# A change to a kernel

A Trainium2 kernel in raw Bass. Each change is traced through the code before it is run; then its result is given, and at the end why.

## The inputs

From the reference program:

~~~python
D_MODEL = 1024
BATCH = 1
SEQ = 512
DEPTH = 1
D_CONV = D_MODEL
CONV_WIDTH = 3
HEAD_DIM = 64
N_HEADS = D_MODEL // HEAD_DIM
N_KV_HEADS = N_HEADS // 8
GROUP = N_HEADS // N_KV_HEADS
WINDOW = 128
BLOCK = 128
N_BUCKETS = 32
MAX_DISTANCE = 128
D_FF = 4 * D_MODEL
EPS = 1e-6
NEG_INF = -1e30
Q_COLS = N_HEADS * HEAD_DIM
KV_COLS = N_KV_HEADS * HEAD_DIM
IN_COLS = 3 * D_CONV + Q_COLS + 2 * KV_COLS + 2 * D_MODEL
SPLITS = (D_CONV, 2 * D_CONV, 3 * D_CONV,
          3 * D_CONV + Q_COLS,
          3 * D_CONV + Q_COLS + KV_COLS,
          3 * D_CONV + Q_COLS + 2 * KV_COLS,
          3 * D_CONV + Q_COLS + 2 * KV_COLS + D_MODEL)
kernel_name = "hybrid_conv_swa_gated_block"
_drawn_inputs = setup_inputs
def setup_inputs(seed: int = 0) -> dict:
    key = jax.random.key(seed)
    ks = jax.random.split(key, 14)
    f32 = jnp.float32
    nrm = lambda k, shape, scale: jax.random.normal(k, shape, f32) * scale
    return {
        "x": nrm(ks[0], (BATCH, SEQ, D_MODEL), 1.0),
        "attn_norm_g": 1.0 + nrm(ks[1], (DEPTH, D_MODEL), 0.05),
        "w_in": nrm(ks[2], (DEPTH, D_MODEL, IN_COLS), D_MODEL ** -0.5),
        "conv_w": nrm(ks[3], (DEPTH, CONV_WIDTH, D_CONV), CONV_WIDTH ** -0.5),
        "w_conv_out": nrm(ks[4], (DEPTH, D_CONV, D_MODEL), D_CONV ** -0.5),
        "attn_sinks": nrm(ks[5], (DEPTH, N_HEADS), 0.5),
        "rel_bias": nrm(ks[6], (N_BUCKETS, N_HEADS), 0.5),
        "w_attn_out": nrm(ks[7], (DEPTH, Q_COLS, D_MODEL), Q_COLS ** -0.5),
        "w_o": nrm(ks[8], (DEPTH, D_MODEL, D_MODEL), D_MODEL ** -0.5),
        "mlp_norm_g": 1.0 + nrm(ks[9], (DEPTH, D_MODEL), 0.05),
        "w_up": nrm(ks[10], (DEPTH, D_MODEL, D_FF), D_MODEL ** -0.5),
        "w_down": nrm(ks[11], (DEPTH, D_FF, D_MODEL), D_FF ** -0.5),
        "final_norm_g": 1.0 + nrm(ks[12], (D_MODEL,), 0.05),
    }
def setup_inputs(seed=0):
    import zlib
    import numpy as np
    out = dict(_drawn_inputs(seed))
    spreads = {}
    factors = {'attn_sinks': 8.0}
    for name, (base, spread) in spreads.items():
        noise = np.random.default_rng([zlib.crc32(name.encode()), seed]).standard_normal(out[name].shape)
        drawn = base * np.exp(spread * noise) if base else spread * noise
        out[name] = __import__('jax').numpy.asarray(drawn.astype(out[name].dtype))
    for name, factor in factors.items():
        out[name] = (out[name] * factor).astype(out[name].dtype)
    return out
~~~

## The kernel

This version passes the check below. Parts that the changes do not touch are left out, as marked.

~~~python
from contextlib import ExitStack
import numpy as np
import concourse.bass as bass
from concourse import mybir
F32 = mybir.dt.float32
F32R = mybir.dt.float32r
ALU = mybir.AluOpType
ACT = mybir.ActivationFunctionType
P = 128
D = 1024
T = 512
KT = D // P
TB = T // P
HEADS, KV, HD = 16, 2, 64
# ... lines 15 to 18 left out
SCALE = HD ** -0.5
# ... lines 20 to 27 left out
STAGES = 12
# ... lines 29 to 82 left out
class Pass:
    def __init__(self, reg, first, end):
        self.reg, self.first, self.end = reg, first, end
def at(f, x, step, it):
    if isinstance(it, int):
        return f(x + step * it)
    v = [f(x + step * i) for i in range(it.first, it.end)]
    slope = v[1] - v[0]
    assert all(b - a == slope for a, b in zip(v, v[1:]))
    return it.reg * slope + (v[0] - slope * it.first)
def keys_of(n):
    return ((1,), P) if isinstance(n, int) and n == 0 else ((0, 1), 0)
def index(it):
    return it if isinstance(it, int) else it.reg
def first_of(it):
    return it if isinstance(it, int) else it.first
def build(nc, x, attn_norm_g, w_in, conv_w, w_conv_out, attn_sinks, rel_bias, w_attn_out, w_o,
          mlp_norm_g, w_up, w_down, final_norm_g, out):
    ctx = ExitStack()
    with ctx:
        base = -(-nc.sbuf_base // 64) * 64
        top = [base]
        def place(name, shape, dt=F32, offset=None):
            size = 4 * int(np.prod(shape[1:]))
            if offset is None:
                offset = top[0]
                top[0] = -(-(offset + size) // 64) * 64
            return nc.alloc_sbuf_tensor_at(name, shape, dt, offset=offset)
# ... lines 111 to 115 left out
        h = place("h", [P, 2, KT, T], F32R)
        qa_at = top[0]
        qa = place("qa", [P, KT, T])
        y = place("y", [P, KT, T])
        ao = place("ao", [P, 4, T], offset=qa_at + 4 * KT * T)
        one_at = top[0]
        bias = place("bias", [P, HEADS, 2 * P])
        qs = place("qs", [P, KT, 2, P], F32R)
        khi = place("khi", [P, KV, T], F32R)
        vnat = place("vnat", [P, TB, KV * HD])
        xn = place("xn", [P, TB, D], offset=one_at)
        mixed = place("mixed", [P, KT, T], offset=one_at)
        hid = place("hid", [P, KT, T], offset=one_at)
        res = place("res", [P, TB, D], offset=one_at + 4 * KT * T)
        top[0] = max(top[0], one_at + 4 * 2 * KT * T)
        two_at = top[0]
        klo = place("klo", [P, KV, T], F32R)
# ... lines 133 to 135 left out
        pv_low = place("pv_low", [HD, T])
        slot_at = [two_at + 2 * KT * T * i for i in range(3)]
        s_hi_tile = [place(f"s_hi_tile{i}", [P, 4, 2 * P], F32R, offset=o) for i, o in enumerate(slot_at)]
        s_lo_tile = [place(f"s_lo_tile{i}", [P, 4, 2 * P], F32R, offset=o + 2 * 4 * 4 * P) for i, o in enumerate(slot_at)]
        top[0] = max(top[0], two_at + 4 * 2 * KT * T)
        raw += [place(f"raw{i}", [P, 1024], offset=two_at + 6 * KT * T + 4 * 1024 * (i - 4)) for i in range(4, 6)]
        ta_at = top[0]
        ta = place("ta", [P, 2, T])
        tz_at = top[0]
        tz = place("tz", [P, 2, T + 2])
        ty_at = top[0]
        ty = place("ty", [P, 2, T])
        rbc = place("rbc", [P, TB, P], offset=ty_at + 4 * T)
        zc11, zc12, zc22 = (place(n, [P, 4, 2 * P], offset=o) for n, o in
                            (("zc11", ta_at), ("zc12", tz_at), ("zc22", ty_at)))
        b2_sum, b1_sum = (place(n, [P, 4, 2 * P], offset=two_at + 6 * KT * T + o) for n, o in
                          (("b2_sum", 0), ("b1_sum", KT * T)))
        m2_sum, m1_sum = (place(n, [P, 4, 2 * P], offset=o) for n, o in (("m2_sum", ta_at), ("m1_sum", tz_at)))
        gfin = place("gfin", [P, D], offset=ty_at)
# ... lines 155 to 160 left out
        home_raw = [place(f"home_raw{i}", [P, 2048], offset=o) for i, o in enumerate(home_at)]
        home_lo = [place(f"home_lo{i}", [P, 2048], F32R, offset=o) for i, o in enumerate(home_at)]
        high = [place(f"high{i}", [P, 2048], F32R, offset=o) for i, o in enumerate(high_at)]
        h2_at = [h_at, h_at + BUF, qa_at + 2 * BUF, qa_at + 3 * BUF, h_at + 2 * BUF, two[3], h_at + 3 * BUF]
        h2_hi = [place(f"h2_hi{i}", [P, 4, 2 * P], F32R, offset=o) for i, o in enumerate(h2_at)]
        h2_lo = [place(f"h2_lo{i}", [P, 4, 2 * P], F32R, offset=o + BUF // 2) for i, o in enumerate(h2_at)]
        h2_sum = [place(f"h2_sum{i}", [P, 4, 2 * P], offset=o + BUF // 2) for i, o in enumerate(h2_at)]
        h2_a11, h2_a12, h2_a21, h2_a22 = (place(n, [P, 4, 2 * P], offset=o) for n, o in (
            ("h2_a11", h2_at[M5]), ("h2_a12", h2_at[M3]), ("h2_a21", h2_at[M7]), ("h2_a22", h2_at[N4] + BUF // 2)))
        hs_at = [qa_at + 2 * BUF, qa_at + 3 * BUF, two[3], two_at + 4 * KV * T + 4 * 8 * 2 * P]
        hs_hi = [place(f"hs_hi{i}", [P, 4, 2 * P], F32R, offset=o) for i, o in enumerate(hs_at)]
        hs_lo = [place(f"hs_lo{i}", [P, 4, 2 * P], F32R, offset=o + BUF // 2) for i, o in enumerate(hs_at)]
        hs_sum = [place(f"hs_sum{i}", [P, 4, 2 * P], offset=o + BUF // 2) for i, o in enumerate(hs_at)]
        hs_part = place("hs_part", [P, 4, 2 * P], offset=hs_at[0])
        g_hi, g_lo = (place(n, [P, 4, 2 * P], F32R, offset=ring[2] + o) for n, o in (("g_hi", 0), ("g_lo", BUF // 2)))
        ident = place("ident", [P, P])
        pcol = place("pcol", [P, 5 * KT])
        rbt = place("rbt", [HEADS, BUCKETS])
        rrow_at = top[0]
        prow = place("prow", [5 * KT, P])
        ext = place("ext", [HEADS, 3 * P])
        rrow = place("rrow", [P, T], offset=rrow_at)
# ... lines 183 to 188 stand in the diff
        ss3 = place("ss3", [P, 2, TB])
        rms3 = place("rms3", [P, 3, TB])
        top_m = place("top_m", [P, 2, 4])
        neg_m = place("neg_m", [P, 2, 4])
        snk_d = place("snk_d", [P, 2, 4])
        den = place("den", [P, 2, 4])
        tot = place("tot", [P, 2, 4])
        rec = place("rec", [P, 2, 4])
        g1, g2 = 0, KT
        bias_rows = nc.dram_tensor("bias_rows", (HEADS, 3 * P), F32)
        h_sums = nc.dram_tensor("h_sums", (4, 2, P, 8 * P), F32)
        pair = [ctx.enter_context(nc.psum_tensor(f"pair{i}", [P, 2, T], F32)) for i in range(4)]
        bank = [pair[i // 2][:, i % 2, :] for i in range(8)]
        def region(s, i):
            chain, n2 = ((1, 0), (3, 1), (1, 0))[s] if s < 3 else (0, 1) if is_up(s) else (1, 3)
            return {N2: n2, M5: 2, M3: 2}.get(i, chain)
        B_SC, B_PT, B_PV, B_VT = 2, 4, 6, 7
        def sem(name):
            return ctx.enter_context(nc.semaphore(name))
        x_in = [sem(f"x_in{b}") for b in range(TB)]
        raw_in = [sem(f"raw_in{i}") for i in range(6)]
        rows_in, table_in, bias_out, bias_in, out_done = (
            sem(n) for n in ("rows_in", "table_in", "bias_out", "bias_in", "out_done"))
        res_in = [sem(f"res_in{i}") for i in range(2)]
        hi_ready, lo_ready = sem("hi_ready"), sem("lo_ready")
        half_ready = [sem(f"half_ready{j}") for j in range(2)]
# ... lines 215 to 221 stand in the diff
        qs_hi, qs_ready, vs_hi, vs_ready = sem("qs_hi"), sem("qs_ready"), sem("vs_hi"), sem("vs_ready")
        qk_ready, logits, shift_ready, exp_ready = (sem(n) for n in
                                                    ("qk_ready", "logits", "shift_ready", "exp_ready"))
        tot_ready, rec_ready, p_ready = sem("tot_ready"), sem("rec_ready"), sem("p_ready")
        t_ready, pt_hi, pt_ready, pv_ready, pv_out = (sem(n) for n in
                                                      ("t_ready", "pt_hi", "pt_ready", "pv_ready", "pv_out"))
        low_out = sem("low_out")
        mix_lo, mix_hi, ao_gated = sem("mix_lo"), sem("mix_hi"), sem("ao_gated")
        merge_step, tile_step = sem("merge_step"), [sem(f"tile_step{j}") for j in range(2)]
        gated, ao_copied, sga = sem("gated"), sem("ao_copied"), sem("sga")
        hs_step, hs_split, hs_ready, hs_out = (sem(n) for n in ("hs_step", "hs_split", "hs_ready", "hs_out"))
        hs_in = [sem(f"hs_in{i}") for i in range(4)]
        rt_ready, h2_raw = sem("rt_ready"), sem("h2_raw")
        h2_sums, h2_split, h2_ready = sem("h2_sums"), sem("h2_split"), sem("h2_ready")
        ss2_ready, rr2_step, rbc_ready = sem("ss2_ready"), sem("rr2_step"), sem("rbc_ready")
        rrow_t, rrow_ready = sem("rrow_t"), sem("rrow_ready")
        b11_in, b22_in = sem("b11_in"), sem("b22_in")
        b12_in, b21_in = sem("b12_in"), sem("b21_in")
        m_hi, m_lo, t_sum = sem("m_hi"), sem("m_lo"), sem("t_sum")
        t1_base, t1_in, t3_in = sem("t1_base"), sem("t1_in"), sem("t3_in")
        copied, summed, relu_done = sem("copied"), sem("summed"), sem("relu_done")
        squared, s_sum, s_hi, s_lo = sem("squared"), sem("s_sum"), sem("s_hi"), sem("s_lo")
        prod, drained, gfin_in = sem("prod"), sem("drained"), sem("gfin_in")
        passed = sem("passed")
        root_done, root3_part, root3_done = sem("root_done"), sem("root3_part"), sem("root3_done")
        ss3_ready, fin_step = sem("ss3_ready"), sem("fin_step")
        gained, gained_late = sem("gained"), sem("gained_late")
        out_early, out_late = [sem(f"out_early{b}") for b in range(TB)], sem("out_late")
        def wait(eng, s, value):
            if not isinstance(value, int) or value > 0:
                eng.wait_ge(s, value)
        def wait_apart(eng, s, value):
            wait(eng, s, value)
            if not isinstance(value, int):
# ... lines 256 to 261 stand in the diff
            eng.wait_ge(prod, 14 * s + 2 * i + 2)
        def wait_strip(eng, s):
            eng.wait_ge(half_ready[1], s + 1)
        def weights(s, kh, nh):
            if s < 4:
                w, row, col = (w_conv_out, w_attn_out, w_in, w_o)[s], 0, COL_GA if s == 2 else 0
            elif is_up(s):
                w, row, col = w_up, 0, D * (s // 2 - 2)
            else:
                w, row, col = w_down, KT * (s // 2 - 2), 0
            return w.rearrange("(k p) n -> p k n", p=P)[:, cols(row + 4 * kh, 4), col + 512 * nh:col + 512 * nh + 512]
        def home_rows(home):
            return home_raw[home][:, :].rearrange("p (k n) -> p k n", k=4)
# ... lines 275 to 302 left out
        def _(sp):
            def load_chunk(c, step, it, src):
                its = [it] if isinstance(it, int) else range(it.first, it.end)
# ... lines 306 to 316 left out
            for b in range(TB):
                sp.dma_start(xn[:, b, :], x[b * P:(b + 1) * P, :]).then_inc(x_in[b], 16)
# ... lines 319 to 325 left out
            sp.wait_ge(xt_ready, TB)
            band = bass.AP(bias_rows, 0, [[1, P], [3 * P, HEADS], [1, 2 * P]])
            sp.dma_start(bias[:, :, :], band).then_inc(bias_in, 16)
# ... lines 329 to 340 left out
            def load_sum(k):
                for part, t in enumerate(gate_part(HS[k])):
# ... lines 343 to 389 left out
            sp.dma_start(gfin[:, :], bass.AP(final_norm_g.tensor, 0, [[0, P], [1, D]])).then_inc(gfin_in, 16)
# ... lines 391 to 402 left out
        def _(pool):
            g = nc.gpsimd
            g.memset(ident[:, :], 0.0).then_inc(ident_step, 1)
            g.memset(eps[:, :], EPS).then_inc(ident_step, 1)
            pool.wait_ge(ident_step, 2)
            g.affine_select(out=ident[:, :], in_=ident[:, :], compare_op=ALU.not_equal, fill=1.0, base=0,
                            pattern=[[-1, P]], channel_multiplier=1).then_inc(ident_step, 1)
            pool.wait_ge(x_in[TB - 1], 16)
# ... lines 411 to 423 left out
            for k in range(4):
                pool.wait_ge(hs_ready, k + 1)
                for part, t in enumerate((hs_hi[k], hs_lo[k])):
                    pool.dma_start(h_sums[k, part, :, :], f32(t[:, :, :]).rearrange("p k n -> p (k n)")
                                   ).then_inc(hs_out, 16)
            for s in range(STAGES):
                pool.wait_ge(b12_in, 16 * (s + 1))
                pool.dma_start(home_rows(home_of(s, "T3")), weights(s, 1, 1), accum_op=ALU.add).then_inc(t3_in, 16)
# ... lines 432 to 437 left out
                pool.dma_start(home_rows(home_of(s, "T1")), weights(s, 0, 1), accum_op=ALU.add).then_inc(t1_in, 16)
            def gain(b):
# ... lines 440 to 442 left out
                g.tensor_tensor(r, r, gfin[:, 512 * ch:512 * ch + 512], ALU.mult).then_inc(gained, 1)
# ... lines 444 to 448 left out
        def _(pe):
            mm = nc.tensor.matmul
            def transposed_strip(s, step, it, t, tstep, rhs, hooks={}, k_wait=None,
                                 bank_wait=None, by_chunk=False, swapped=False):
                first = first_of(it)
                w = wgt[weight_slot(s + step * first)][:, :, :].rearrange("p c (k n) -> p c k n", k=KT)
# ... lines 455 to 457 left out
                for q, (j, e) in enumerate(quarters):
                    if e == 0 and t + tstep * first > 0:
                        who = FREES[KINDS[t - 1 + tstep * first]][j]
# ... lines 461 to 466 left out
                    for k in range(4 * e, 4 * e + 4):
# ... lines 468 to 471 left out
                        mm(bank[j][:, :], wh, rhs[:, 0, k, :], start=(k == 0), stop=False)
                        mm(bank[j][:, :], wh, rhs[:, 1, k, :], start=False, stop=False)
                        last = mm(bank[j][:, :], wl, rhs[:, 0, k, :], start=False, stop=(k == KT - 1))
# ... lines 475 to 478 left out
            def scores(n, qd):
# ... lines 480 to 485 left out
                for i in range(4):
                    head = 4 * qd + i
                    acc = bank[B_SC + i // 2][:, 256 * (i % 2) + lo:256 * (i % 2) + 256]
# ... lines 489 to 493 left out
            def transpose_probs(n, qd):
# ... lines 495 to 497 left out
                for kb in kbs:
                    for i in range(4):
                        c = 2 * (i % 2) + i // 2
                        last = nc.tensor.transpose(bank[B_PT + kb][:, c * P:(c + 1) * P],
                                                   pr[:, qd % 2, i, kb * P:(kb + 1) * P], ident[:, :])
                    last.then_inc(t_ready, 2 // len(kbs))
            def values(n, qd):
                wait(pe, pt_ready, 8 * n + (2 * qd + 2))
                if qd == 0:
                    wait(pe, vs_ready, n + 1)
                wait(pe, pv_out, 4 * n + qd)
                kg = qd // 2
                steps = [(kb, part) for kb in keys_of(n)[0] for part in range(2)]
                for e, (kb, part) in enumerate(steps):
                    last = mm(bank[B_PV][:, :], vs[:, kb, kg, :, :].rearrange("p a d -> p (a d)"), pt[:, part, kb, :],
# ... lines 513 to 519 stand in the diff
            pe.wait_ge(ident_step, 3)
            idle_transposes(28)
# ... lines 522 to 528 stand in the diff
                if b == 0:
                    pe.wait_ge(rows_in, 16 * 3)
                    nc.tensor.transpose(bank[KT - 1][:, T - 5 * KT:T], prow[:, :], ident[0:5 * KT, 0:5 * KT]
                                        ).then_inc(par_t, 1)
# ... lines 533 to 539 stand in the diff
                for b in range(TB):
                    last = nc.tensor.transpose(bank[B_VT][:, b * P:(b + 1) * P], ty[:, 1, b * P:(b + 1) * P],
                                               ident[:, :])
                last.then_inc(vt_done, 1)
            with pe.Fori(0, 2) as i:
                it = Pass(i, 0, 2)
                transposed_strip(S_Q, 2, it, 1, 2, h)
                transposed_strip(S_Q + 1, 2, it, 2, 2, h)
            value_transposes()
            def mixer_block(n, it, before):
                def on(f, m, qd):
                    return lambda: f(m, qd)
                prev = before is not None
                transposed_strip(S_MIX, 3, it, 5, 3, h, hooks={
                    1: [on(values, before, 2)] if prev else [],
                    2: [on(scores, n, 0)] + ([on(transpose_probs, before, 3)] if prev else [])})
                transposed_strip(S_MIX + 1, 3, it, 6, 3, h, hooks={
                    0: ([on(values, before, 3)] if prev else []) + [on(scores, n, 1)],
# ... lines 558 to 567 left out
            def conv_gate_strips(first):
                for n in (first, first + 1):
# ... lines 570 to 572 left out
            def residual_transposes(i, j, r):
                for k in range(4):
                    for b in range(2):
                        last = nc.tensor.transpose(four(r)[:, k, b * P:(b + 1) * P],
                                                   res[:, 2 * i + b, 512 * j + k * P:512 * j + (k + 1) * P], ident[:, :])
                last.then_inc(rt_ready, 1)
            def row_transposes():
                pe.wait_ge(rbc_ready, 1)
                pe.wait_ge(h2_raw, 12)
                for b in range(TB):
                    last = nc.tensor.transpose(bank[7][:, b * P:(b + 1) * P], rbc[:, b, :], ident[:, :])
# ... lines 584 to 589 left out
            def up_product(s, i, fresh, between=None):
# ... lines 591 to 598 left out
                for kind in range(3):
                    if kind == 0:
# ... lines 601 to 603 left out
                        elif s == 2 and i in HS:
                            pe.wait_ge(hs_in[HS.index(i)], 32)
# ... lines 606 to 624 left out
            def product(s, i, fresh, between=None):
# ... lines 626 to 631 left out
                for at_, (b, kind) in enumerate(order):
# ... lines 633 to 746 left out
        def _(act):
# ... lines 748 to 753 left out
            def hi_chunks(s, step=0, it=0, chunks=(0, 1)):
                s1 = s + step * first_of(it)
                for e in chunks:
                    c, c1 = 2 * s + e, 2 * s1 + e
                    wait(act, raw_in[raw_slot(c1)], at(lambda v: 16 * raw_uses(v), c, 2 * step, it))
                    if e == 0:
                        slot_free(s - 2, step, it)
                    a(wgt[weight_slot(s1)][:, 0, 1024 * e:1024 * e + 1024], raw[raw_slot(c1)][:, :],
                      ACT.Copy).then_inc(hi_ready, 1)
            act.dma_start(prow[0:KT, :], attn_norm_g.rearrange("a (k p) -> (a k) p", p=P)).then_inc(rows_in, 16)
            act.dma_start(prow[KT:2 * KT, :], mlp_norm_g.rearrange("a (k p) -> (a k) p", p=P)).then_inc(rows_in, 16)
            act.dma_start(prow[2 * KT:5 * KT, :], conv_w.rearrange("a t (k p) -> (a t k) p", p=P)).then_inc(rows_in, 16)
            act.wait_ge(ident_step, 2)
# ... lines 767 to 783 stand in the diff
            act.wait_ge(half_ready[1], 1)
            for kg in range(KV):
                for up in range(2):
                    a(khi[HD * up:HD * up + HD, kg, :], bank[1][HD * kg:HD * kg + HD, :], ACT.Copy,
                      scale=SCALE).then_inc(k_hi, 1)
            def sum_high(k):
                act.wait_ge(hs_step, (3, 5, 7, 9)[k])
                a(hs_hi[k][:, :, :], hs_sum[k][:, :, :], ACT.Copy).then_inc(hs_split, 1)
            for m in range(4):
                hi_chunks(S_Q + 1 + m)
                if m:
                    sum_high(m - 1)
                act.wait_ge(half_ready[0], 2 + m)
                a(qa[:, 2 * m, :], bank[0][:, :], ACT.Copy).then_inc(free_act[0], 1)
            sum_high(3)
            def stage_queries(n):
                wait(act, qk_ready, 4 * n)
                act.wait_ge(free_dve[1], frees("D", 1, S_MIX - 1))
                act.wait_ge(free_act[0], frees("A", 0, S_MIX - 1))
                for par in range(2):
                    half = slice(HD * par, HD * par + HD)
                    a(qs[half, :, par, ::-1], qa[half, :, cols(n * P, P)], ACT.Copy).then_inc(qs_hi, 1)
            def stage_values(n):
# ... lines 807 to 811 left out
                a(vs[:, kbs[0]:2, :, 0, :], vnat[:, blocks, :].rearrange("p b (g d) -> p b g d", g=KV),
                  ACT.Copy).then_inc(vs_hi, 1)
            def exponentials(n, qd):
                wait(act, shift_ready, 4 * n + (qd + 1))
                _, lo = keys_of(n)
                for i in range(4):
                    v = pr[:, qd % 2, i, lo:2 * P]
                    a(v, v, ACT.Exp, bias=neg_m[:, qd % 2, i:i + 1], accum_out=den[:, qd % 2, i:i + 1])
                a(snk_d[:, qd % 2, :], snk_d[:, qd % 2, :], ACT.Exp).then_inc(exp_ready, 1)
            def probs_hi(n, qd):
                wait(act, pv_ready, 4 * n + qd)
                kbs, _ = keys_of(n)
                for kb in kbs:
                    wait(act, t_ready, 8 * n + (2 * qd + kb + 1))
                    a(pt[:, 0, kb, :], bank[B_PT + kb][:, :], ACT.Copy).then_inc(pt_hi, 2 // len(kbs))
            def lo_share(n, qd):
                wait(act, pv_ready, 4 * n + (qd + 1))
                a(pv_low[:, :], bank[B_PV][HD:2 * HD, :], ACT.Copy).then_inc(low_out, 1)
            def mixer_block(n, it, before):
                if before is not None:
                    probs_hi(before, 2)
                stage_queries(n)
                hi_chunks(S_MIX + 1, 3, it)
                if before is not None:
                    lo_share(before, 2)
                for j in range(2):
                    act.wait_ge(half_ready[j], at(lambda v: v + 1, 5, 3, it))
                    a(ta[:, j, :], bank[j][:, :], ACT.Copy).then_inc(free_act[j], 1)
                    if j == 0 and before is not None:
                        probs_hi(before, 3)
                hi_chunks(S_MIX + 2, 3, it)
                if before is not None:
                    lo_share(before, 3)
# ... lines 845 to 847 left out
                if before is None:
# ... lines 849 to 859 left out
            def conv_gate_of(n, j):
# ... lines 861 to 865 left out
                dst = mixed[:, 2 * n + j, :] if n < 2 else ta[:, j, :]
                a(dst, bank[j][:, :], ACT.Sigmoid).then_inc(free_act[j], 1)
            def attn_gate_of(at_):
                if at_ < 3:
                    act.wait_ge(summed, 7 + at_)
                    z = (zc11, zc22, zc12)[at_]
# ... lines 872 to 876 left out
            def high_part(s, i):
                n, name = unit(s, i), MOVING[i]
                if name in ("T2", "T4"):
                    act.wait_ge(t_sum, 2 * s + ("T2", "T4").index(name) + 1)
# ... lines 881 to 889 left out
                a(high[n % 2][:, :], home_raw[home_of(s, name)][:, :], ACT.Copy).then_inc(m_hi, 1)
            def s_high(s, i):
                at_ = part_no(s, i)
                if i in (M1, N2, N4):
                    if s == 0:
                        for j in range(2):
                            act.wait_ge(free_dve[j], frees("D", j, S_OUT - 1))
# ... lines 897 to 904 left out
                else:
                    act.wait_ge(s_sum, 4 * PARTED.index(s) + {M7: 1, M6: 2, M5: 3, M3: 4}[i])
# ... lines 907 to 910 left out
                else:
                    wait_used(act, PARTED[(at_ - 3) // 7], (at_ - 3) % 7)
                a(s_hi_tile[slot_of(s, i)][:, :, :], part_source(s, i)[:, :, :], ACT.Copy).then_inc(s_hi, 1)
            def copy_out(s, dst, i, scale=1.0):
                act.wait_ge(prod, 14 * s + 2 * i + 2)
                if s == 0:
                    act.wait_ge(conv1, 6 * TB)
                    for j in range(2):
                        act.wait_ge(free_dve[j], frees("D", j, S_OUT - 1))
# ... lines 920 to 923 left out
                a(dst[:, :, :], four(region(s, i))[:, :, :], ACT.Copy, scale=scale).then_inc(copied, 1)
# ... lines 925 to 970 left out
            a(ao_corner(1, 0), four(region(1, N4))[:, :, :], ACT.Copy).then_inc(ao_copied, 1)
# ... lines 972 to 996 left out
            def raw_corner(at_, dst, j, r):
                act.wait_ge(rt_ready, at_ + 1)
                for k in range(4):
                    a(dst[:, k, :], four(r)[:, k, :], ACT.Copy,
                      scale=pcol[:, g2 + 4 * j + k:g2 + 4 * j + k + 1]).then_inc(h2_raw, 1)
            def h2_high(i):
# ... lines 1003 to 1009 left out
                a(h2_hi[i][:, :, :], src[:, :, :], ACT.Copy).then_inc(h2_split, 1)
            def square_part(n, b, ch, ready):
                act.wait_ge(drained, ready)
                wait(act, ss2_ready, n)
                a(ty[:, 0, :], res[:, b, 512 * ch:512 * ch + 512], ACT.Square,
                  accum_out=ss2[:, ch, b:b + 1]).then_inc(ss2_ready, 1)
            def square(s, at_):
                src, i, j = ((zc11, 0, 0), (zc22, 1, 1), (zc12, 0, 1), (zc11, 1, 0))[at_]
                act.wait_ge(relu_done, 4 * ((s - 4) // 2) + at_ + 1)
                if at_ == 0:
                    act.wait_ge(s_lo, part_no(s - 1, N4) + 1)
                a(a_part(s, i, j), src[:, :, :], ACT.Square).then_inc(squared, 1)
            def sum_squares(b, ch, part):
                a(tz[:, 0, 0:512], res[:, b, 512 * ch:512 * ch + 512], ACT.Square,
                  accum_out=ss3[:, part, b:b + 1]).then_inc(ss3_ready, 1)
# ... lines 1025 to 1048 left out
            for s in range(4, STAGES, 2):
                first = s == 4
                high_part(s, N2)
                if first:
# ... lines 1053 to 1056 left out
                if first:
                    h2_high(M6)
                copy_out(s, zc11, M1)
                if first:
# ... lines 1061 to 1064 left out
                if first:
                    act.wait_ge(rr2_step, 1)
                    a(rr2[:, 0, :], ss2[:, 2, :], ACT.Sqrt, bias=eps[:, :], scale=1.0 / D).then_inc(rr2_step, 1)
                if first:
# ... lines 1069 to 1073 left out
                if first:
                    act.wait_ge(rrow_t, 1)
                    a(rrow[:, :], bank[7], ACT.Copy).then_inc(rrow_ready, 1)
# ... lines 1077 to 1108 left out
            a(rms3[:, 0, :], ss3[:, 0, :], ACT.Identity, bias=eps[:, :], scale=1.0 / D).then_inc(root3_part, 1)
            act.wait_ge(root3_part, 1)
            def root_of(b):
# ... lines 1112 to 1115 left out
                a(rms3[:, 1, b:b + 1], ss3[:, 1, b:b + 1], ACT.Sqrt, bias=rms3[:, 0, b:b + 1],
                  scale=1.0 / D).then_inc(root3_done, 1)
            def scale_early(b):
# ... lines 1119 to 1124 left out
                a(res[:, b, 512 * ch:512 * ch + 512], res[:, b, 512 * ch:512 * ch + 512], ACT.Copy,
                  scale=rms3[:, 2, b:b + 1]).then_inc(out_early[b], 1)
# ... lines 1127 to 1131 left out
            root_of(3)
            scale_early(3)
            act.wait_ge(out_early[3], 1)
            act.dma_start(out[3 * P:TB * P, 512:D], res[:, 3, 512:D]).then_inc(out_done, 16)
        @block.vector
        def _(dve):
            v = nc.vector
            def lo_chunks(s, step=0, it=0, chunks=(0, 1)):
                s1 = s + step * first_of(it)
                for e in chunks:
                    wait(dve, hi_ready, at(lambda w: 2 * w + e + 1, s, step, it))
                    w = wgt[weight_slot(s1)]
# ... lines 1144 to 1149 stand in the diff
                v.tensor_scalar(xn[:, b, :], xn[:, b, :], rms[:, 1, b:b + 1], None, ALU.mult).then_inc(xn_ready, 1)
                if b == 0:
# ... lines 1152 to 1163 stand in the diff
                dve.wait_ge(k_hi, 2 * kg + 2)
                for up in range(2):
                    i = v.scalar_tensor_tensor(out=klo[HD * up:HD * up + HD, kg, :], in0=bank[1][src, :],
                                               scalar=SCALE, in1=f32(khi[src, kg, :]), op0=ALU.mult,
                                               op1=ALU.subtract)
            i.then_inc(free_dve[1], 1)
            def h_part(part, i, j):
                return f32(four_of(h[:, part, :, :], i, j))
            def step_done(n):
                dve.wait_ge(hs_step, n)
            def h_s3():
                v.tensor_tensor(hs_part[:, :, :], h_part(0, 0, 0), h_part(0, 1, 0), ALU.subtract).then_inc(hs_step, 1)
                v.tensor_tensor(hs_sum[0][:, :, :], h_part(1, 0, 0), h_part(1, 1, 0), ALU.subtract).then_inc(hs_step, 1)
                step_done(2)
                v.tensor_tensor(hs_sum[0][:, :, :], hs_part[:, :, :], hs_sum[0][:, :, :], ALU.add).then_inc(hs_step, 1)
            def h_s2():
                step_done(3)
                v.scalar_tensor_tensor(out=hs_sum[1][:, :, :], in0=h_part(0, 1, 1), scalar=-1.0, in1=hs_sum[0][:, :, :],
                                       op0=ALU.mult, op1=ALU.subtract).then_inc(hs_step, 1)
                step_done(4)
                v.tensor_tensor(hs_sum[1][:, :, :], hs_sum[1][:, :, :], h_part(1, 1, 1), ALU.subtract).then_inc(hs_step, 1)
            def h_s1():
                step_done(5)
                v.tensor_tensor(hs_sum[2][:, :, :], h_part(0, 0, 0), hs_sum[1][:, :, :], ALU.add).then_inc(hs_step, 1)
                step_done(6)
                v.tensor_tensor(hs_sum[2][:, :, :], hs_sum[2][:, :, :], h_part(1, 0, 0), ALU.add).then_inc(hs_step, 1)
            def h_s4():
                step_done(5)
                v.tensor_tensor(hs_sum[3][:, :, :], h_part(0, 0, 1), hs_sum[1][:, :, :], ALU.add).then_inc(hs_step, 1)
                step_done(8)
                v.tensor_tensor(hs_sum[3][:, :, :], hs_sum[3][:, :, :], h_part(1, 0, 1), ALU.add).then_inc(hs_step, 1)
            def sum_low(k):
                dve.wait_ge(hs_split, k + 1)
                v.tensor_tensor(hs_lo[k][:, :, :], hs_sum[k][:, :, :], f32(hs_hi[k][:, :, :]), ALU.subtract
                                ).then_inc(hs_ready, 1)
            def query_tile(m):
                dve.wait_ge(half_ready[1], 2 + m)
                v.tensor_copy(qa[:, 2 * m + 1, :], bank[1][:, :]).then_inc(free_dve[1], 1)
# ... lines 1202 to 1218 left out
            v.tensor_copy(vnat[:, :, :], bank[B_VT][:, :].rearrange("p (b n) -> p b n", b=TB)).then_inc(v_ready, 1)
            def stage_queries(n):
                for par in range(2):
                    half, other = slice(HD * par, HD * par + HD), slice(HD - HD * par, 2 * HD - HD * par)
                    wait(dve, qs_hi, 2 * n + (par + 1))
                    v.tensor_tensor(qs[other, :, par, ::-1], qa[half, :, cols(n * P, P)], f32(qs[half, :, par, ::-1]),
                                    ALU.subtract).then_inc(qs_ready, 1)
            def stage_values(n):
                wait(dve, vs_hi, n + 1)
                for kb in keys_of(n)[0]:
                    i = v.tensor_tensor(vs[:, kb, :, 1, :],
                                        vnat[:, cols(n + kb - 1, 1), :].rearrange("p b (g d) -> p (b g) d", g=KV),
                                        f32(vs[:, kb, :, 0, :]), ALU.subtract)
                i.then_inc(vs_ready, 1)
            def add_bias(n, qd):
                wait_apart(dve, qk_ready, 4 * n + (qd + 1))
                _, lo = keys_of(n)
                for i in range(4):
                    head = 4 * qd + i
                    i_ = v.tensor_tensor_reduce(
                        out=pr[:, qd % 2, i, lo:2 * P],
                        in0=bank[B_SC + i // 2][:, 256 * (i % 2) + lo:256 * (i % 2) + 256],
                        in1=bias[:, head, lo:2 * P], scale=1.0, scalar=sink[:, head:head + 1], op0=ALU.add,
                        op1=ALU.max, accum_out=top_m[:, qd % 2, i:i + 1])
                i_.then_inc(logits, 1)
                wait(dve, logits, 4 * n + (qd + 1))
                v.tensor_scalar(neg_m[:, qd % 2, :], top_m[:, qd % 2, :], -1.0, None, ALU.mult)
                v.tensor_tensor(snk_d[:, qd % 2, :], sink[:, 4 * qd:4 * qd + 4], top_m[:, qd % 2, :],
                                ALU.subtract).then_inc(shift_ready, 1)
            def normalise(n, qd):
                s = qd % 2
                wait(dve, exp_ready, 4 * n + (qd + 1))
                v.tensor_tensor(tot[:, s, :], den[:, s, :], snk_d[:, s, :], ALU.add).then_inc(tot_ready, 1)
# ... lines 1252 to 1255 left out
                for i in range(4):
                    w = pr[:, s, i, lo:2 * P]
                    i_ = v.tensor_scalar(w, w, rec[:, s, i:i + 1], None, ALU.mult)
                i_.then_inc(p_ready, 1)
            def probs_lo(n, qd):
                kbs, _ = keys_of(n)
                for kb in kbs:
                    wait(dve, pt_hi, 8 * n + (2 * qd + kb + 1))
                    v.tensor_tensor(pt[:, 1, kb, :], bank[B_PT + kb][:, :], f32(pt[:, 0, kb, :]),
                                    ALU.subtract).then_inc(pt_ready, 2 // len(kbs))
# ... lines 1266 to 1272 left out
            def conv(n, it, j):
                dve.wait_ge(half_ready[j], at(lambda w: w + 1, 6, 3, it))
                dve.wait_ge(free_act[j], at(lambda w: frees("A", j, w), 5, 3, it))
                v.tensor_tensor(tz[:, j, 2:T + 2], bank[j][:, :], ta[:, j, :], ALU.mult).then_inc(free_dve[j], 1)
                dve.wait_ge(free_dve[j], at(lambda w: frees("D", j, w), 6, 3, it))
                def tap(i):
                    return pcol[:, cols(n * 2 + (j + (2 + i) * KT), 1)]
                v.tensor_scalar(ty[:, j, :], tz[:, j, 2:T + 2], tap(2), None, ALU.mult).then_inc(conv1, 1)
                for i in (1, 0):
                    dve.wait_ge(conv1, n * 6 + (3 * j + 2 - i))
                    v.scalar_tensor_tensor(out=ty[:, j, :], in0=tz[:, j, i:T + i], scalar=tap(i), in1=ty[:, j, :],
                                           op0=ALU.mult, op1=ALU.add).then_inc(conv1, 1)
            def conv_gate(n, it, j):
                dve.wait_ge(half_ready[j], at(lambda w: w + 1, 7, 3, it))
                wait(dve, conv1, n * 6 + (3 * j + 3))
                v.tensor_tensor(y[:, cols(n * 2 + j, 1), :], bank[j][:, :].rearrange("p (a n) -> p a n", a=1),
                                ty[:, j:j + 1, :], ALU.mult).then_inc(free_dve[j], 1)
            def mixer_block(n, it, before):
                first = before is None
# ... lines 1292 to 1327 left out
            def sum_t2(s):
# ... lines 1329 to 1335 left out
                v.tensor_tensor(t2, b11, t3, ALU.add).then_inc(t_sum, 1)
            def sum_t4(s):
# ... lines 1338 to 1348 left out
                v.tensor_tensor(t4, b21, t2, ALU.add).then_inc(t_sum, 1)
            def low_part(s, i):
                n, home = unit(s, i), home_of(s, MOVING[i])
                dve.wait_ge(m_hi, n + 1)
                v.tensor_tensor(home_lo[home][:, :], home_raw[home][:, :], f32(high[n % 2][:, :]),
                                ALU.subtract).then_inc(m_lo, 1)
            def s_low(s, i):
                slot = slot_of(s, i)
                dve.wait_ge(s_hi, part_no(s, i) + 1)
                v.tensor_tensor(s_lo_tile[slot][:, :, :], part_source(s, i)[:, :, :], f32(s_hi_tile[slot][:, :, :]),
                                ALU.subtract).then_inc(s_lo, 1)
            def s3(s):
                if s == 0:
                    for j in range(2):
                        dve.wait_ge(free_dve[j], frees("D", j, S_OUT - 1))
# ... lines 1364 to 1369 left out
                v.tensor_tensor(a_part(s, 1, 0), a_part(s, 0, 0), a_part(s, 1, 0), ALU.subtract).then_inc(s_sum, 1)
            def s2(s):
                dve.wait_ge(s_sum, 4 * PARTED.index(s) + 1)
                if s == 3:
                    dve.wait_ge(mix_hi, 4)
                v.scalar_tensor_tensor(out=sum_of(s, 2)[:, :, :], in0=a_part(s, 1, 1), scalar=-1.0, in1=a_part(s, 1, 0),
                                       op0=ALU.mult, op1=ALU.subtract).then_inc(s_sum, 1)
            def s1(s):
                dve.wait_ge(s_sum, 4 * PARTED.index(s) + 2)
                if s == 1:
                    dve.wait_ge(s_lo, part_no(0, M5) + 1)
                v.tensor_tensor(sum_of(s, 1)[:, :, :], a_part(s, 0, 0), sum_of(s, 2)[:, :, :], ALU.add).then_inc(s_sum, 1)
            def s4(s):
                dve.wait_ge(s_sum, 4 * PARTED.index(s) + 3)
                dve.wait_ge(s_lo, part_no(s, N2) + 1)
                v.tensor_tensor(a_part(s, 0, 1), a_part(s, 0, 1), sum_of(s, 2)[:, :, :], ALU.add).then_inc(s_sum, 1)
# ... lines 1386 to 1389 left out
            def drain_n4(s, b):
                before = drained_before(s) + 6 + b + (1 if s == STAGES - 1 else 0)
                dve.wait_ge(prod, 14 * s + 2 * N4 + b + 1)
                dve.wait_ge(drained, before)
                r = res[:, 2 + b, 0:512]
                v.tensor_tensor(r, r, pair[region(s, N4)][:, b, :], ALU.add).then_inc(drained, 1)
            def drain_last_m3(b):
# ... lines 1397 to 1400 left out
                v.tensor_tensor(r, r, pair[region(s, M3)][:, b, :], ALU.add).then_inc(drained, 1)
            def h2_low(i):
                src = {M1: h2_a11, N2: h2_a12, N4: h2_a22}.get(i, h2_sum[i])
                dve.wait_ge(h2_split, i + 1)
                v.tensor_tensor(h2_lo[i][:, :, :], src[:, :, :], f32(h2_hi[i][:, :, :]), ALU.subtract).then_inc(h2_ready, 1)
            def h2_s3_s2():
                dve.wait_ge(h2_raw, 16)
                v.tensor_tensor(h2_sum[M7][:, :, :], h2_a11[:, :, :], h2_a21[:, :, :], ALU.subtract).then_inc(h2_sums, 1)
                dve.wait_ge(h2_sums, 1)
                v.scalar_tensor_tensor(out=h2_sum[M6][:, :, :], in0=h2_a22[:, :, :], scalar=-1.0, in1=h2_sum[M7][:, :, :],
                                       op0=ALU.mult, op1=ALU.subtract).then_inc(h2_sums, 1)
            def h2_s1_s4():
                dve.wait_ge(h2_sums, 2)
                v.tensor_tensor(h2_sum[M5][:, :, :], h2_a11[:, :, :], h2_sum[M6][:, :, :], ALU.add).then_inc(h2_sums, 1)
                v.tensor_tensor(h2_sum[M3][:, :, :], h2_a12[:, :, :], h2_sum[M6][:, :, :], ALU.add).then_inc(h2_sums, 1)
            def token_sums():
                dve.wait_ge(ss2_ready, 2 * TB)
                v.tensor_tensor(ss2[:, 2, :], ss2[:, 0, :], ss2[:, 1, :], ALU.add).then_inc(rr2_step, 1)
# ... lines 1419 to 1431 left out
            def sum_c11(s):
                dve.wait_ge(copied, 3 * up_no(s) + 1)
                dve.wait_ge(prod, 14 * s + 2 * N2 + 2)
                v.tensor_tensor(summed_to(s, zc11, 0, 0, M5)[:, :, :], zc11[:, :, :], four(region(s, N2)),
                                ALU.add).then_inc(summed, 1)
            def sum_c22(s):
                dve.wait_ge(copied, 3 * up_no(s) + 3)
                dve.wait_ge(prod, 14 * s + 2 * M7 + 2)
                v.tensor_tensor(summed_to(s, zc22, 1, 1, N4)[:, :, :], zc22[:, :, :], four(region(s, M7)),
                                ALU.subtract).then_inc(summed, 1)
            def sum_c12(s):
                dve.wait_ge(prod, 14 * s + 2 * M3 + 2)
                v.tensor_tensor(summed_to(s, zc12, 0, 1, M3)[:, :, :], zc12[:, :, :], four(region(s, M3)),
                                ALU.add).then_inc(summed, 1)
            def gate_conv(at_):
# ... lines 1447 to 1455 left out
                v.tensor_tensor(u, u, src[:, :, :], ALU.mult).then_inc(gated, 1)
            def merge(at_):
                dve.wait_ge(sga, 1 if at_ == 0 else 4)
                dve.wait_ge(summed, 4) if at_ == 0 else dve.wait_ge(ao_copied, 1)
                v.tensor_tensor(zc11[:, :, :], zc11[:, :, :], ao_corner(at_, 0), ALU.mult).then_inc(merge_step, 1)
                dve.wait_ge(merge_step, at_ + 1)
                dve.wait_ge(gated, 2)
                u = four_of(mixed, at_, 0)
                v.tensor_tensor(u, u, zc11[:, :, :], ALU.add).then_inc(mix_lo, 1)
            def gate_attn(at_):
                z, i = ((zc22, 1), (zc12, 0))[at_]
                dve.wait_ge(sga, at_ + 2)
                dve.wait_ge(summed, at_ + 5)
                u = four_of(mixed, i, 1)
                v.tensor_tensor(u, u, z[:, :, :], ALU.mult).then_inc(ao_gated, 1)
            def merge_tile(n, j):
                k = 2 * n + j
                dve.wait_ge(free_act[j], frees("A", j, S_OUT + n))
                v.tensor_tensor(ty[:, j, :], y[:, k, :], ta[:, j, :], ALU.mult).then_inc(tile_step[j], 1)
                dve.wait_ge(tile_step[j], n - 1)
                dve.wait_ge(ao_gated, 2)
                v.tensor_tensor(mixed[:, k, :], mixed[:, k, :], ty[:, j, :], ALU.add).then_inc(mix_hi, 1)
            def relu(s, at_):
                z, src, i = ((zc11, zc11, 0), (zc22, zc22, 1), (zc12, zc12, 0), (zc11, four(region(s, N4)), 1))[at_]
                if at_ < 3:
                    dve.wait_ge(summed, 3 * up_no(s) + at_ + 1)
# ... lines 1482 to 1485 left out
                v.scalar_tensor_tensor(out=z[:, :, :], in0=src[:, :, :], scalar=0.0, in1=factors, op0=ALU.max,
                                       op1=ALU.mult).then_inc(relu_done, 1)
# ... lines 1488 to 1571 left out
            drain(3, 0, 0, 0, M1, ALU.add)
# ... lines 1573 to 1577 left out
            drain(3, 1, 0, 0, N2, ALU.add)
            low_part(3, M5)
            s_low(3, M7)
            drain(3, 2, 0, 1, M6, ALU.subtract)
            low_part(3, M7)
            dve.wait_ge(res_in[1], 16)
            drain(3, 3, 1, 1, M5, ALU.add)
# ... lines 1585 to 1587 left out
            drain(3, 4, 1, 1, M7, ALU.subtract)
# ... lines 1589 to 1591 left out
            drain(3, 5, 0, 1, M3, ALU.add)
# ... lines 1593 to 1619 left out
            def gain(b):
# ... lines 1621 to 1623 left out
                v.tensor_tensor(r, r, gfin[:, 512 * ch:512 * ch + 512], ALU.mult).then_inc(gained_late, 1)
            def scale_late(b):
# ... lines 1626 to 1628 left out
                v.scalar_tensor_tensor(out=r, in0=r, scalar=rms3[:, 2, b:b + 1], in1=gfin[:, 512 * ch:512 * ch + 512],
                                       op0=ALU.mult, op1=ALU.mult).then_inc(out_late, 1)
            for s in range(4, STAGES, 2):
                last = s + 2 > STAGES - 1
                if s > 4:
                    drain(s - 1, 5, 1, 0, N4, ALU.add)
# ... lines 1635 to 1655 left out
                drain(s + 1, 0, 0, 0, M1, ALU.add)
# ... lines 1657 to 1659 left out
                if last:
                    drain(s + 1, 1, 0, 0, N2, ALU.add)
# ... lines 1662 to 1665 left out
                drain(s + 1, 1 + more, 0, 1, M6, ALU.subtract)
                s_low(s + 1, M7)
                low_part(s + 1, M7)
                drain(s + 1, 2 + more, 1, 1, M5, ALU.add)
                s_low(s + 1, M3)
                low_part(s + 1, M3)
                drain(s + 1, 3 + more, 1, 1, M7, ALU.subtract)
# ... lines 1673 to 1678 left out
                else:
                    sum_t2(s + 2)
                    drain(s + 1, 4 + more, 0, 1, M3, ALU.add)
# ... lines 1682 to 1695 left out
            v.tensor_scalar(res[:, 2, 512:D], res[:, 2, 512:D], rms3[:, 2, 2:3], None, ALU.mult).then_inc(out_early[2], 1)
# ... lines 1697 to 1715 left out
~~~

## The check

Each version is built for the chip and then run in the instruction-level simulator with its race detector on. The run must end, and the outputs must be finite and agree with the reference within bounds. A version can fail by a data race, a semaphore race, a deadlock, NaN or inf, wrong values, a read of memory that it has not written, or a refusal by the build. The simulator fills memory that was never written with NaN and refuses most reads of bytes that still belong to an earlier tile.

## Change 1, to the kernel above

~~~diff
--- before.py
+++ after.py
@@ -183,6 +183,7 @@
         sink = place("sink", [P, HEADS])
         eps = place("eps", [P, 1])
         ssq = place("ssq", [P, TB])
+        ssq_half = place("ssq_half", [P, 1])
         rms = place("rms", [P, 2, TB])
         ss2 = place("ss2", [P, 3, TB])
         rr2 = place("rr2", [P, 2, TB])
@@ -215,7 +216,7 @@
         free_act = [sem(f"free_act{j}") for j in range(2)]
         free_dve = [sem(f"free_dve{j}") for j in range(2)]
         ident_step, zeroed, ext_step = sem("ident_step"), sem("zeroed"), sem("ext_step")
-        par_t, par_ready = sem("par_t"), sem("par_ready")
+        par_t, par_ready, half_sq = sem("par_t"), sem("par_ready"), sem("half_sq")
         sq_done, rms_step, xn_ready, xt_ready = sem("sq_done"), sem("rms_step"), sem("xn_ready"), sem("xt_ready")
         h_hi, h_ready = sem("h_hi"), sem("h_ready")
         k_hi, vt_done, v_ready, conv1 = sem("k_hi"), sem("vt_done"), sem("v_ready"), sem("conv1")
@@ -256,6 +257,13 @@
                 eng.sem_inc(passed, 1)
         def f32(ap):
             return ap.bitcast(F32)
+        def x_half(k, i):
+            first = k // 2 % 2 * 2 * P
+            return bank[x_bank(k, i)][:, first:first + 2 * P]
+        def x_bank(k, i):
+            return 4 * i + k // 4 * 2 + k % 2
+        X_HALVES = [(0, 0), (1, 0), (2, 0), (0, 1), (1, 1), (2, 1), (3, 0), (3, 1)] + [(k, i) for k in range(4, KT)
+                                                                                      for i in range(2)]
         def cols(start, size):
             return bass.ds(start, size)
         def wait_used(eng, s, i):
@@ -513,7 +521,7 @@
                               start=(e == 0), stop=(e == len(steps) - 1))
                 last.then_inc(pv_ready, 1)
             def x_transpose(b, k):
-                return nc.tensor.transpose(bank[k][:, b * P:(b + 1) * P], xn[:, b, k * P:(k + 1) * P], ident[:, :])
+                return nc.tensor.transpose(x_half(k, b // 2)[:, b % 2 * P:b % 2 * P + P], xn[:, b, k * P:(k + 1) * P], ident[:, :])
             def idle_transposes(n):
                 for _ in range(n):
                     nc.tensor.transpose(bank[KT - 2][:, 3 * P:T], ident[:, :], ident[:, :])
@@ -522,7 +530,7 @@
             for b in range(TB):
                 pe.wait_ge(xn_ready, b + 1)
                 for k in range(KT):
-                    if b == 1 and k == KT - 1:
+                    if b == 2 and k == 5:
                         pe.wait_ge(par_ready, 1)
                     last = x_transpose(b, k)
                 last.then_inc(xt_ready, 1)
@@ -533,7 +541,7 @@
                 if b < TB - 1:
                     idle_transposes(4)
             def first_tile(k):
-                pe.wait_ge(h_ready, k + 1)
+                pe.wait_ge(h_ready, X_HALVES.index((k, 1)) + 1)
             transposed_strip(S_KV, 0, 0, 0, 0, h, k_wait=first_tile, by_chunk=True, swapped=True)
             def value_transposes():
                 pe.wait_ge(free_act[0], 1)
@@ -767,17 +775,26 @@
             a(rms[:, 0, 0:1], eps[:, :], ACT.Sqrt)
             for b in range(TB):
                 act.wait_ge(x_in[b], 16)
-                a(ta[:, :, :].rearrange("p a n -> p (a n)"), xn[:, b, :], ACT.Square,
+                n = D if b < TB - 1 else T
+                a(ta[:, :, :].rearrange("p a n -> p (a n)")[:, 0:n], xn[:, b, 0:n], ACT.Square,
                   accum_out=ssq[:, b:b + 1]).then_inc(sq_done, 1)
                 act.wait_ge(sq_done, b + 1)
-                a(rms[:, 0, b:b + 1], ssq[:, b:b + 1], ACT.Sqrt, bias=eps[:, :], scale=1.0 / D).then_inc(root_done, 1)
+                if b == TB - 1:
+                    act.wait_ge(half_sq, 1)
+                a(rms[:, 0, b:b + 1], ssq[:, b:b + 1], ACT.Sqrt, bias=eps[:, :] if b < TB - 1 else ssq_half[:, :],
+                  scale=1.0 / D).then_inc(root_done, 1)
             hi_chunks(S_KV, chunks=(0,))
             act.wait_ge(par_ready, 1)
-            act.wait_ge(xt_ready, TB)
-            for k in range(KT):
-                if k == KT // 2:
+            for at_, (k, i) in enumerate(X_HALVES):
+                if (k, i) in ((0, 0), (0, 1)):
+                    act.wait_ge(xt_ready, TB if i else 2)
+                if (k, i) == (KT // 2, 0):
                     hi_chunks(S_KV, chunks=(1,))
-                a(h[:, 0, k, :], bank[k][:, :], ACT.Copy, scale=pcol[:, g1 + k:g1 + k + 1]).then_inc(h_hi, 1)
+                before = [n for n in range(at_) if x_bank(*X_HALVES[n]) == x_bank(k, i)]
+                if before:
+                    act.wait_ge(h_ready, before[-1] + 1)
+                c = slice(2 * P * i, 2 * P * i + 2 * P)
+                a(h[:, 0, k, c], x_half(k, i), ACT.Copy, scale=pcol[:, g1 + k:g1 + k + 1]).then_inc(h_hi, 1)
             hi_chunks(S_Q)
             act.wait_ge(half_ready[0], 1)
             a(ty[:, 1, :], bank[0][:, :], ACT.Copy).then_inc(free_act[0], 1)
@@ -1144,6 +1161,11 @@
                     v.tensor_tensor(w[:, 1, 1024 * e:1024 * e + 1024], raw[raw_slot(2 * s1 + e)][:, :],
                                     f32(w[:, 0, 1024 * e:1024 * e + 1024]), ALU.subtract).then_inc(lo_ready, 1)
             for b in range(TB):
+                if b == TB - 1:
+                    dve.wait_ge(x_in[b], 16)
+                    v.tensor_tensor_reduce(out=ty[:, 0, :], in0=xn[:, b, T:D], in1=xn[:, b, T:D], scale=1.0 / D,
+                                           scalar=eps[:, :], op0=ALU.mult, op1=ALU.add, accum_out=ssq_half[:, :]
+                                           ).then_inc(half_sq, 1)
                 dve.wait_ge(root_done, b + 1)
                 v.reciprocal(rms[:, 1, b:b + 1], rms[:, 0, b:b + 1]).then_inc(rms_step, 1)
                 dve.wait_ge(rms_step, b + 1)
@@ -1152,12 +1174,13 @@
                     dve.wait_ge(par_t, 1)
                     v.tensor_copy(pcol[:, :], bank[KT - 1][:, T - 5 * KT:T]).then_inc(par_ready, 1)
             lo_chunks(S_KV, chunks=(0,))
-            for k in range(KT):
-                if k == KT // 2:
+            for at_, (k, i) in enumerate(X_HALVES):
+                if (k, i) == (KT // 2, 0):
                     lo_chunks(S_KV, chunks=(1,))
-                dve.wait_ge(h_hi, k + 1)
-                v.scalar_tensor_tensor(out=h[:, 1, k, :], in0=bank[k][:, :], scalar=pcol[:, g1 + k:g1 + k + 1],
-                                       in1=f32(h[:, 0, k, :]), op0=ALU.mult, op1=ALU.subtract).then_inc(h_ready, 1)
+                c = slice(2 * P * i, 2 * P * i + 2 * P)
+                dve.wait_ge(h_hi, at_ + 1)
+                v.scalar_tensor_tensor(out=h[:, 1, k, c], in0=x_half(k, i), scalar=pcol[:, g1 + k:g1 + k + 1],
+                                       in1=f32(h[:, 0, k, c]), op0=ALU.mult, op1=ALU.subtract).then_inc(h_ready, 1)
             lo_chunks(S_Q)
             for kg in range(KV):
                 src = slice(HD * kg, HD * kg + HD)
~~~

### Trace

1. Hunks in order.
 - `ssq_half` [P,1] is placed after `ssq`; later offsets move by 64 bytes.
 - Semaphore `half_sq` is added.
 - `x_half`, `x_bank`, `X_HALVES` are added: a new layout of the transposed x in PSUM.
 - `x_transpose` targets `x_half(k, b // 2)`.
 - The PE wait on `par_ready` moves from b=1,k=7 to b=2,k=5.
 - `first_tile` waits on `h_ready` by index in `X_HALVES`.
 - ACT: the square of block 3 covers 512 columns, the root takes bias `ssq_half`, and the h high parts go in 16 halves with waits on `xt_ready` and `h_ready`.
 - DVE: a `tensor_tensor_reduce` is added at b=3, writing `ty[:, 0, :]` and `ssq_half`; the h low parts go in 16 halves.

2. The layout. `4 * i + k // 4 * 2 + k % 2`: for i=0, k=0..7 gives banks 0,1,0,1,2,3,2,3; for i=1 it gives 4,5,4,5,6,7,6,7. The start `k // 2 % 2 * 256` is 0,0,256,256,0,0,256,256. So each (k,i) owns 256 distinct columns of one bank. The b offset `b % 2 * P` adds 0 or 128, and 256+128+128 = 512 stays inside the bank. Tokens 256i..256i+255 match `slice(2*P*i, 2*P*i+2*P)` in h. The map is one to one.

3. Do other early PE writes hit these banks? `idle_transposes` writes bank 6 columns 384:512. Those columns belong to k=6, i=1, b=3. The last idle batch comes after b=2, and b=3 rewrites them afterwards on the same in-order PE. The b=2 write of k=6 is 256:384 and is untouched. Transposes overwrite, and `first_mm` clears bits, not data, so packing several in a bank is sound under the Trainium skill's "PSUM — Partial Sum Buffer" page.

4. The parameter transpose. After b=0, PE writes `bank[KT - 1][:, T - 5 * KT:T]`, that is bank 7 columns 472:512. DVE reads it after `par_t` and raises `par_ready`. Which PE write next touches bank 7? b=1 writes banks 0 to 3 only. At b=2, k=0..4 go to banks 4,5,4,5,6, and k=5 to bank 7, exactly where `if b == 2 and k == 5` waits. DVE's copy comes in its b=0 trip, needing `par_t` only, so there is no cycle.

5. ACT reading banks 0 and 1 while PE is still transposing. `act.wait_ge(xt_ready, TB if i else 2)` fires with 2 at (0,0), so b=0 and b=1 have completed. Remaining PE transposes write banks 4 to 7. ACT's first three halves lie in banks 0,1,0. Position 3, (0,1), is the first on bank 4 and waits for 4. All later halves follow that wait. No bank is shared between a PE transpose and these reads.

6. ACT against DVE on one bank. The order with banks: 0 (0,0) b0; 1 (1,0) b1; 2 (2,0) b0; 3 (0,1) b4; 4 (1,1) b5; 5 (2,1) b4; 6 (3,0) b1; 7 (3,1) b5; 8 b2; 9 b6; 10 b3; 11 b7; 12 b2; 13 b6; 14 b3; 15 b7. ACT waits `before[-1] + 1`: at 2 for 1, at 5 for 4, at 6 for 2, at 7 for 5, at 12 for 9, at 15 for 12. So DVE has finished the earlier half of the bank before ACT opens the second. DVE at position n waits `h_hi` n+1, after ACT's read of that half. Each bank alternates, with no collision.

7. Could these waits cycle? ACT at position 7 needs DVE position 4, which needs only `h_hi` 5. ACT does chunk 1 of the high weights before position 8; DVE's `lo_chunks(S_KV, chunks=(1,))` before position 8 needs `hi_ready` 2. ACT at 8 has no `before`. No loop of waits appears.

8. The first strip writes banks 0 and 1. `first_tile(k)` waits 4,5,6,8,10,12,14,16 for k=0..7. Both halves of each k are ready: (2,0) is position 2, (3,0) position 6, below the waits 6 and 8. Bank 0's last reader is position 2, cleared by the wait of 4 at k=0. Bank 1's last reader is position 6, so what if the strip opens bank 1 at k=0? The quarter order and the call site of `k_wait` are left out. The old wait gives evidence: at k=0 it was only `h_ready` 1, which frees old bank 0 alone; opening bank 1 there would have raced with position 1 in a version that passes. So bank 0 is opened first, and bank 1 follows k=3 of the first quarter, after 8, with position 6 done. This holds by inference, not by a printed line.

9. The new reduce. `in0` and `in1` are both `xn[:, 3, 512:1024]`, SBUF fp32, same quadrant; `scalar=eps[:, :]` is [P,1]. In `add_bias` the same instruction seeds the `op1` reduction with `scalar`, so `ssq_half` = eps + sum(x²)/1024 over the upper half. ACT then takes sqrt(ssq/1024 + ssq_half), with ssq the lower half. The sum equals the old one, with eps counted once.

10. Its inputs. xn is guarded by `dve.wait_ge(x_in[b], 16)`. Has DVE seen the eps memset? DVE has passed `root_done` 3 by b=3; ACT waited `ident_step` 2 before its roots, so eps is ordered. ACT reads `ssq_half` after `act.wait_ge(half_sq, 1)`. The in-place scale of xn block 3 waits `root_done` 4, which follows both the ACT square and `half_sq`. DVE issues the reduce before that wait, so no deadlock.

11. Scratch `ty[:, 0, :]`. ACT's square uses ta, and its V copy uses `ty[:, 1, :]`. The printed next writer of `ty[:, 0, :]` is `conv`, far later and behind `half_ready`. `zc22`, `gfin` and the other printed aliases belong to later stages; pool lines 411-423 are left out. The slice `[:, 0:n]` of ta is 512 wide at b=3 and matches its input.

12. The parameter column. ACT waits `par_ready`; DVE reads `pcol` after `h_hi`, which follows that wait, so its own earlier write is complete.

13. Other users of the renumbered counts. `value_transposes` writes bank 7 after `free_act[0]`, which follows the strip and so `h_ready` 16. The `hs` sums come after DVE's `k_hi` wait, likewise after 16. Any `h_ready` or `h_hi` wait in left-out lines cannot be checked. The bias DMA over xn still waits `xt_ready` 4, which follows the reduce by way of `root_done` and `xn_ready`.

14. Weighing: no printed line yields a fault. One semaphore and 64 bytes are small. The riskiest new access is the strip's write to bank 1 while (3,0) is still unread there; `X_HALVES.index((k, 1)) + 1`, 8 at k=3, closes it given bank 0 first. Second is the ACT and DVE bank sharing, closed by `act.wait_ge(h_ready, before[-1] + 1)`. The forecast is a pass; if it fails, a data race around bank 1 is likeliest.

Verdict before the run: it passes the check (chance of passing: 87 in 100).

### Result

The version passed the check.

## Why change 1 passed

A near version failed with a data race:

~~~text
PsumBankConflict: PSUM bank conflict (core 0): DVE READ(pair0) and the earlier Activation READ(pair0) both use PSUM bank 0, partitions 0-31, and nothing orders them: the earlier instruction is Activation instruction #15 and engine DVE is only synchronized with Activation instructions through #14.
Prior Instruction I-5236 : ACT Activation out=[dt.float32r@h_57_set+512:[[8192, 128], [1, 256]]] in=[dt.float32@pair0_set+256:[[1024, 128], [1, 256]], 0, dt.float32@pcol_163_set+1:[[40, 128], [1, 1]], 0] func=ActivationFunctionType.Copy  update:S[h_hi]++1
[cut]
~~~

From that version to this one (the hunks that bear on the fault; 2 others are left out):

~~~diff
--- before.py
+++ after.py
@@ -259,5 +259,10 @@
             return ap.bitcast(F32)
         def x_half(k, i):
-            return bank[k // 2 + 4 * i][:, k % 2 * 2 * P:k % 2 * 2 * P + 2 * P]
+            first = k // 2 % 2 * 2 * P
+            return bank[x_bank(k, i)][:, first:first + 2 * P]
+        def x_bank(k, i):
+            return 4 * i + k // 4 * 2 + k % 2
+        X_HALVES = [(0, 0), (1, 0), (2, 0), (0, 1), (1, 1), (2, 1), (3, 0), (3, 1)] + [(k, i) for k in range(4, KT)
+                                                                                      for i in range(2)]
         def cols(start, size):
             return bass.ds(start, size)
@@ -780,19 +785,15 @@
                   scale=1.0 / D).then_inc(root_done, 1)
             hi_chunks(S_KV, chunks=(0,))
-            def input_high(k, i):
-                a(h[:, 0, k, 2 * P * i:2 * P * i + 2 * P], x_half(k, i), ACT.Copy,
-                  scale=pcol[:, g1 + k:g1 + k + 1]).then_inc(h_hi, 1)
             act.wait_ge(par_ready, 1)
-            act.wait_ge(xt_ready, 2)
-            for k in range(2):
-                input_high(k, 0)
-            act.wait_ge(xt_ready, TB)
-            for k in range(2):
-                input_high(k, 1)
-            for k in range(2, KT):
-                if k == KT // 2:
+            for at_, (k, i) in enumerate(X_HALVES):
+                if (k, i) in ((0, 0), (0, 1)):
+                    act.wait_ge(xt_ready, TB if i else 2)
+                if (k, i) == (KT // 2, 0):
                     hi_chunks(S_KV, chunks=(1,))
-                for i in range(2):
-                    input_high(k, i)
+                before = [n for n in range(at_) if x_bank(*X_HALVES[n]) == x_bank(k, i)]
+                if before:
+                    act.wait_ge(h_ready, before[-1] + 1)
+                c = slice(2 * P * i, 2 * P * i + 2 * P)
+                a(h[:, 0, k, c], x_half(k, i), ACT.Copy, scale=pcol[:, g1 + k:g1 + k + 1]).then_inc(h_hi, 1)
             hi_chunks(S_Q)
             act.wait_ge(half_ready[0], 1)
@@ -1174,16 +1175,11 @@
                     v.tensor_copy(pcol[:, :], bank[KT - 1][:, T - 5 * KT:T]).then_inc(par_ready, 1)
             lo_chunks(S_KV, chunks=(0,))
-            def input_low(at_, k, i):
+            for at_, (k, i) in enumerate(X_HALVES):
+                if (k, i) == (KT // 2, 0):
+                    lo_chunks(S_KV, chunks=(1,))
                 c = slice(2 * P * i, 2 * P * i + 2 * P)
                 dve.wait_ge(h_hi, at_ + 1)
                 v.scalar_tensor_tensor(out=h[:, 1, k, c], in0=x_half(k, i), scalar=pcol[:, g1 + k:g1 + k + 1],
                                        in1=f32(h[:, 0, k, c]), op0=ALU.mult, op1=ALU.subtract).then_inc(h_ready, 1)
-            for at_ in range(4):
-                input_low(at_, at_ % 2, at_ // 2)
-            for k in range(2, KT):
-                if k == KT // 2:
-                    lo_chunks(S_KV, chunks=(1,))
-                for i in range(2):
-                    input_low(2 * k + i, k, i)
             lo_chunks(S_Q)
             for kg in range(KV):
~~~

The change could most easily have broken where ACT and DVE read `x_half` tiles that share a PSUM bank. Each bank now holds two halves, and ACT runs ahead of DVE. The PSUM page says any two engines on one bank × quadrant collide, reads against reads included, at disjoint columns too.

`x_bank` puts (0,0) in bank 0 and (1,0) in bank 1. Where a bank returns, as at (2,0), `act.wait_ge(h_ready, before[-1] + 1)` holds ACT until DVE has read the earlier half. In the other direction, `dve.wait_ge(h_hi, at_ + 1)` puts DVE behind ACT's read of the same half.

The near version used `bank[k // 2 + 4 * i]`, so (0,0) and (1,0) both lay in bank 0, and `input_high` had no wait on `h_ready`. After its first copy ACT went on to (1,0), the message's instruction #15: it reads `pair0_set+256` and writes `h_57_set+512`, which is k=1, i=0. DVE's read of pair0 was ordered only through #14; that it is `input_low` of (0,0), which waits for `h_hi` 1, is likely, since the message does not name the DVE instruction. The new wait and the alternating banks remove that overlap.

On a chip. No chip run of this version is shown, and a pass in the simulator leaves that open.

The trace in hindsight. The forecast was right. Step 6 decided it: recounting `X_HALVES` gives the same bank sequence, and the waits 1, 4, 2, 5, 9, 12 at positions 2, 5, 6, 7, 12, 15; positions 13 and 14 wait for 10 and 11, which the step did not list. Step 8 rested on left-out quarter order and on an inference from the old `k + 1` wait; the pass settles, for the simulator, that bank 1 is free when the strip opens it. Steps 11 and 13 left users in unseen lines open; the pass shows no conflict there in the simulator.

To carry over. When PSUM tiles read by both ACT and DVE are repacked two to a bank, list the bank of each read in issue order and check that the engine running ahead waits for the other's last read of that bank, even when both only read and the columns differ.
